# A change to a kernel

A Trainium2 kernel in raw Bass. Each change is traced through the code before it is run; then its result is given, and at the end why.

## The inputs

From the reference program:

~~~python
D_MODEL = 1024
BATCH = 1
SEQ = 256
DEPTH = 1
PLE_DIM = 256
EPS = 1e-6
ROPE_THETA = 10000.0
MOBA_HEADS = 8
MOBA_HEAD_DIM = 64
MOBA_BLOCK = 256
MOBA_TOPK = 3
MOBA_Q_CHUNK = 16
MOBA_WIDTH = MOBA_HEADS * MOBA_HEAD_DIM
MLA_HEADS = 8
MLA_Q_LORA = 256
MLA_KV_LORA = 128
MLA_NOPE_DIM = 64
MLA_ROPE_DIM = 32
MLA_V_DIM = 64
MLA_QK_DIM = MLA_NOPE_DIM + MLA_ROPE_DIM
MLA_WIDTH = MLA_HEADS * MLA_V_DIM
MLA_Q_BLOCK = 128
N_EXPERTS = 32
TOP_K = 4
D_EXPERT = 1024
SWIGLU_LIMIT = 7.0
SWIGLU_ALPHA = 1.702
EXPERT_ROW_BLOCK = 128
IN_SPLITS = (MOBA_WIDTH, MOBA_WIDTH, MOBA_WIDTH, MLA_Q_LORA, MLA_KV_LORA, MLA_ROPE_DIM, D_MODEL, D_MODEL)
D_IN = 3 * MOBA_WIDTH + MLA_Q_LORA + MLA_KV_LORA + MLA_ROPE_DIM + 2 * D_MODEL
CHUNK = 64
N_MEM = 256
MEM_HEADS = 4
MEM_HEAD_DIM = D_MODEL // MEM_HEADS
MIX_WIDTH = D_MODEL
HG_WIDTH = MIX_WIDTH // 2
HG_HEADS = 4
HG_HEAD_DIM = HG_WIDTH // HG_HEADS
SB_WIDTH = MIX_WIDTH - HG_WIDTH
SB_HEADS = 8
SB_BLOCK = 128
D_FF = 2816
def setup_inputs(seed=0):
    out = dict(first_inputs(seed))
    for name, value in second_inputs(seed + 1).items():
        if name != "x":
            out[name + "_2"] = value
    return out
def setup_inputs(seed=0):
    import zlib
    import numpy as np
    out = dict(_drawn_inputs(seed))
    spreads = {}
    factors = {'moba_q_norm': 3.197,
     'moba_k_norm': 4.007,
     'mla_q_lat_norm': 8.0,
     'mla_kv_lat_norm': 4.194,
     'mla_q_norm': 3.175,
     'mla_k_norm': 4.929,
     'b_gate_up': 8.0,
     'b_down': 8.0,
     'g_ple': 8.0,
     'ffn1_norm_2': 7.203,
     'mix_norm_2': 3.469,
     'hg_gnorm_2': 8.0,
     'sb_gnorm_2': 29.698,
     'mem_q_norm_2': 8.0,
     'mem_kv_norm_2': 8.0,
     'ffn2_norm_2': 22.838}
    for name, (base, spread) in spreads.items():
        noise = np.random.default_rng([zlib.crc32(name.encode()), seed]).standard_normal(out[name].shape)
        drawn = base * np.exp(spread * noise) if base else spread * noise
        out[name] = __import__('jax').numpy.asarray(drawn.astype(out[name].dtype))
    for name, factor in factors.items():
        out[name] = (out[name] * factor).astype(out[name].dtype)
    return out
~~~

## The kernel

This version passes the check below. Parts that the changes do not touch are left out, as marked.

~~~python
from contextlib import ExitStack
from typing import NamedTuple
import numpy as np
import concourse.bass as bass
from concourse import mybir
F32 = mybir.dt.float32
F32R = mybir.dt.float32r
BF16 = mybir.dt.bfloat16
I32 = mybir.dt.int32
ALU = mybir.AluOpType
ACT = mybir.ActivationFunctionType
AXX = mybir.AxisListType.X
S, D, EPS = 256, 1024, 1e-6
# ... lines 14 to 28 left out
    for half, cc, cs in ((32, C_RC, C_RS), (16, C_MC, C_MS)):
# ... lines 30 to 71 left out
class Plan:
    def __init__(self):
        self.parts, self.of = [], {}
        add = self.add
# ... lines 76 to 108 left out
        for x, c0 in (("hv", 1024), ("hg", 1536)):
# ... lines 110 to 118 left out
    def add(self, key, parts, expert=-1, split=True):
        self.of[key] = [len(self.parts) + i for i in range(len(parts))]
# ... lines 121 to 127 left out
    def place(self):
        self.spare = self.of["gate_up", 0][0] + NS
        ring = [i for i in range(len(self.parts)) if i != self.spare]
        self.slot, self.after, self.load_n = ({} for _ in range(3))
# ... lines 132 to 134 left out
        self.slot[self.spare], self.load_n[self.spare], self.after[self.spare] = NS, 16, self.of["out", 1][1]
    def on_vector(self, i):
        return i != self.of["ple_gate", 0][0]
class Count:
    def __init__(self, name, sem, known):
        self.name, self.sem, self.known, self.new = name, sem, known, {}
        self.last = None
    def stage(self, name):
        self.at, self.n = self.sem(f"{self.name}_{name}_done"), 0
    def now(self, *keys):
        self.n += 1
        for k in keys:
            assert k not in self.new, k
            self.new[k] = (self.at, self.n)
        self.last = self.at, self.n
        return self.at, 1
# ... lines 151 to 161 left out
def build(nc, d, out, known):
    plan = Plan()
    parts, of = plan.parts, plan.of
    with ExitStack() as ctx:
# ... lines 166 to 179 left out
        (x_t,) = place("xres", 2 * D, F32)
        xr_t, xr32 = place("xr", 4 * D, F32R, F32)
# ... lines 182 to 191 left out
        PS = ctx.enter_context(nc.psum_tensor("PS", [128, 8, 512], F32))
# ... lines 193 to 218 left out
        def rows(w, k0, nk, c0, n):
            return w[k0 * 128:(k0 + nk) * 128, c0:c0 + n].rearrange("(k p) n -> p k n", p=128)
        stat_at = [0]
        def stats(n):
            o = stat_at[0]
            stat_at[0] += n
            assert stat_at[0] <= 640
            return stat[:, o:o + n]
# ... lines 227 to 232 left out
        def hi(i):
            return held(ring_r, i, SLOT // 2)
        def lo(i):
            return held(ring_r, i, 0)
        def chunks(v, i):
            return v.rearrange("p (k n) -> p k n", k=parts[i].k)
        pe, act, dve, pool = (Count(n, sem, known.get(n)) for n in ("pe", "act", "dve", "pool"))
        def ready(i):
            if not parts[i].split:
                return loaded[plan.slot[i]], plan.load_n[i]
            return (dve if plan.on_vector(i) else pool)["lo", i]
        (x_in0, x_in1, id_in, colv_in, rowv_in, tables_in, hm_in, bgu_in, bd_in, wr_in, p_in, mem_in, final_in, out_done) = (
            sem(n + "_loaded") for n in ("x0", "x1", "ident", "colv", "rowv", "tables", "hm", "b_gu", "b_down",
                                         "w_router", "p", "mem", "final_norm", "out"))
# ... lines 247 to 249 left out
        tail = of["down", NE - 1][1]
# ... lines 251 to 257 left out
        xs = W(12096, 2, D)
        rx = stats(2)
# ... lines 260 to 276 left out
        s0 = PS[:, 4:6, :].rearrange("p b (j k) -> p (b j) k", j=4)
        yv = PS[:, 6:8, :].rearrange("p b (j q) -> p (b j) q", j=2)
        rc = bc(C(C_RC, 64).rearrange("p (h e) -> p h e", h=2), [128, 2, 16, 32], 2)
        rs = bc(C(C_RS, 64).rearrange("p (h e) -> p h e", h=2), [128, 2, 16, 32], 2)
        mc = bc(C(C_MC, 32).rearrange("p (h e) -> p h e", h=2), [128, 2, 8, 16], 2)
        ms = bc(C(C_MS, 32).rearrange("p (h e) -> p h e", h=2), [128, 2, 8, 16], 2)
        ss_a, ss_l, ss_b = stats(32), stats(4), stats(32)
        ss_q, ss_k = ss_b[:, 0:16], ss_b[:, 16:32]
# ... lines 285 to 292 stand in the diff
        PGr, PGr4 = R32(8192, 2, 256), R32(8192, 2, 4, 64)
        PGb = [B16(8704 + 512 * i, 2, 4, 128) for i in range(2)]
        PW = [R32(9728 + 256 * i, 256) for i in range(2)]
        gm, sg, uc = W(10240, 512), W(10752, 512), W(11264, 512)
        hh = gm
        HT = W(11776, 4, 128)
        YRh, YRl = R32(12288, 512), R32(12800, 512)
        BGU, R0, BD, WR = 20288, 15360, 16512, 17536
# ... lines 301 to 306 left out
        m8, nmx, sm_r = W(R0 + 400, 2, 8), stats(2), stats(2)
# ... lines 308 to 310 left out
        cs = stats(2)
# ... lines 312 to 322 left out
        normed = W(0, 2, D)
        KT, VM = 19968, 17920
        kT, vm = W(KT, 8, 256), W(VM, 2, 1024)
        mem, mem_sq, mT = W(14336, D), W(KT, D), xT
        pp = W(0, 2, 1024)
        hT = (R32(6144, 22, 256), R32(6144 + 5632, 22, 256))
# ... lines 329 to 350 left out
        lb, om, mxx, eb = stats(4), stats(4), stats(4), stats(4)
        ss_hg, ss_sb = stats(8), stats(16)
# ... lines 353 to 357 left out
        mixed = W(2048, 2, D)
        SBS = 64 ** -0.5
# ... lines 360 to 379 left out
        final_g = W(KT, 1024)
        m_mx, m_sm = [stats(2) for _ in range(4)], [stats(2) for _ in range(4)]
# ... lines 382 to 389 left out
        def tensor(e):
            def turn_pair(src, c0, m, bank, key):
                for c in range(m):
                    for h in range(2):
                        o = PS[:, bank, c * 256 + h * 128:c * 256 + h * 128 + 128]
                        t = e.transpose(o, src[:, h, (c0 + c) * 128:(c0 + c + 1) * 128], ident)
                t.then_inc(*pe.now(key))
            def tok(lT, of_w, h, o, key, chunk=None, nk=8):
                kper = nk // len(of_w)
                hs = slice(h * 128, (h + 1) * 128)
                for k in range(nk):
                    i, kk = of_w[k // kper], k % kper
                    if h == 0 and kk == 0:
                        e.wait_ge(*ready(i))
                    if chunk is not None and k % 2 == 0:
                        e.wait_ge(*dve[chunk, k // 2])
                    whi, wlo = chunks(hi(i), i), chunks(lo(i), i)
                    e.matmul(o, lT[0][:, k, hs], whi[:, kk, :], start=k == 0, stop=False, skip_group_check=True)
                    e.matmul(o, lT[0][:, k, hs], wlo[:, kk, :], start=False, stop=False, skip_group_check=True)
                    t = e.matmul(o, lT[1][:, k, hs], whi[:, kk, :], start=False, stop=k == nk - 1, skip_group_check=True)
                t.then_inc(*pe.now(key, *[("w", i) for i in of_w if h == 1]))
            def tok_part(lT, of_w, part, h, o, key, waits=()):
# ... lines 412 to 415 left out
                whi, wlo = chunks(hi(i), i), chunks(lo(i), i)
                for kk in range(nk):
                    k = part * nk + kk
                    if waits and kk % 2 == 0:
                        e.wait_ge(*waits[kk // 2])
                    if h == 0 and i == 0:
                        e.wait_ge(*dve["lo", 0, kk])
                    last = k == nk * len(of_w) - 1
                    e.matmul(o, lT[0][:, k, hs], whi[:, kk, :], start=k == 0, stop=False, skip_group_check=True)
                    e.matmul(o, lT[0][:, k, hs], wlo[:, kk, :], start=False, stop=False, skip_group_check=True)
                    t = e.matmul(o, lT[1][:, k, hs], whi[:, kk, :], start=False, stop=last, skip_group_check=True)
                t.then_inc(*pe.now(*([key] if last else [(key, part)]), *([("w", i)] if h else [])))
            def feat(rT, i, bank, key, chunk=None):
                e.wait_ge(*ready(i))
                whi, wlo = chunks(hi(i), i), chunks(lo(i), i)
                for j in range(2):
                    js, o = slice(j * 128, (j + 1) * 128), PS[:, bank, j * 256:(j + 1) * 256]
                    for k in range(8):
                        if chunk is not None and j == 0 and k % 2 == 0:
# ... lines 435 to 645 left out
            def logits(k):
                e.wait_ge(*(dve if k // 2 % 2 else act)["hT", k // 2, k % 2])
# ... lines 648 to 678 left out
            def gather(g, i, bank):
                e.wait_ge(*dve["PG", g])
                for c in range(2):
                    for h in range(2):
                        for z, half in enumerate((hnh, hnl)):
                            t = e.matmul(PS[:, bank, c * 256:(c + 1) * 256], half[:, h, 256 * i + c:256 * i + 256:2],
# ... lines 685 to 696 left out
            def gate_up(n):
# ... lines 698 to 703 left out
                for bank, c0 in ((BG, 0), (BU, DE)):
                    for hf in range(2):
                        e.matmul(PS[hf * 64:hf * 64 + 64, bank, :], one_e, bgub[0:96, c0 + hf * 512:c0 + hf * 512 + 512],
# ... lines 707 to 713 left out
                for kp in range(4):
                    if n == 0 and kp < 3:
                        gather(0, kp + 1, first_gathers[kp + 1])
                    w = of["gate_up", n][kp]
                    e.wait_ge(*ready(w))
                    if i == 0:
                        e.wait_ge(*dve["XG", g, kp])
                    for kk in range(2):
                        for bank, c0 in ((BG, 0), (BU, DE)):
                            for hf in range(2):
                                t = e.matmul(PS[hf * 64:hf * 64 + 64, bank, :],
                                             XG[g % 2][:, 2 * kp + kk, i * 64:(i + 1) * 64],
                                             chunks(raw(w), w)[:, kk, c0 + hf * 512:c0 + hf * 512 + 512], start=False,
                                             stop=kp == 3 and kk == 1, skip_group_check=True)
                    t.then_inc(*pe.now(("w", w), *([("gu", n)] if kp == 3 else [])))
            def beside(n):
# ... lines 730 to 732 left out
                if n in MEM_T:
                    j = MEM_T.index(n)
                    e.wait_ge(*dve["mem_n", j // 2])
                    for c in range(4):
                        k = 4 * (j % 2) + c
                        t = e.transpose(PS[:, BM, c * 128:(c + 1) * 128], mem[:, k * 128:(k + 1) * 128], ident)
# ... lines 739 to 750 left out
            def down(n):
                for kp in range(2):
                    if kp:
                        beside(n + 1)
                    w = of["down", n][kp]
                    if w != tail:
                        e.wait_ge(*ready(w))
                    for kk in range(4):
                        if w == tail:
                            e.wait_ge(*((tail_in[kk], 16) if kk < 3 else ready(w)))
                        for dh in range(2):
                            t = e.matmul(PS[dh * 64:dh * 64 + 64, BDN, :], HT[:, kk, kp * 64:kp * 64 + 64],
                                         chunks(raw(w), w)[:, kk, dh * 512:(dh + 1) * 512], start=kp == 0 and kk == 0,
                                         stop=kp == 1 and kk == 3, skip_group_check=True)
                    t.then_inc(*pe.now(("w", w), *([("dn", n)] if kp == 1 else [])))
            def combine(n):
                e.wait_ge(*dve["YR", n])
                for half in (YRh, YRl):
                    for h in range(2):
                        for dh in range(2):
                            p0 = dh * 64
                            t = e.matmul(PS[:, BY + 2 * h + dh, :], PW[n % 2][p0:p0 + 64, h * 128:(h + 1) * 128],
                                         half[p0:p0 + 64, :], start=False, stop=False, skip_group_check=True)
# ... lines 774 to 787 stand in the diff
                e.wait_ge(o_bias, 16)
                e.transpose(PS[:, 5, 0:16], obr, ident[0:16, 0:16]).then_inc(o_pe, 1)
                for j in range(8):
                    e.wait_ge(o_dma[j % 2], 32 * (j // 2 + 1))
                    e.wait_ge(o_v, 2 + 5 * j)
                    for i in range(2):
                        for k in range(8):
                            m = e.matmul(PS[:, 4, i * 256:(i + 1) * 256], ob[j % 2][:, i, k, :], hT32[:, k, :],
                                         start=k == 0, stop=k == 7)
                    m.then_inc(o_pe, 1)
                e.wait_ge(o_v, 2 + 5 * 8)
                for j in range(4):
                    e.wait_ge(o_dma[j % 2], 128 + 16 * (j // 2 + 1))
                    for kk in range(2):
                        for h in range(2):
                            for nb in range(2):
                                m = e.matmul(PS[:, 4 + 2 * h + nb, :], oh[:, 2 * j + kk, h * 128:(h + 1) * 128],
                                             ob2[j % 2][:, kk, nb * 512:(nb + 1) * 512],
                                             start=(j == 0 and kk == 0), stop=(j == 3 and kk == 1))
# ... lines 807 to 819 left out
            for n in range(NE):
# ... lines 821 to 830 left out
                if n == 1:
# ... lines 832 to 836 left out
                    for h in range(2):
                        for dh in range(2):
                            e.matmul(PS[:, BY + 2 * h + dh, :], cT[:, h * 128:(h + 1) * 128], bd[:, dh * 512:(dh + 1) * 512],
                                     start=True, stop=False, skip_group_check=True)
                if n:
                    e.wait_ge(*act["PW", n])
                    e.wait_ge(*dve["cs", n])
                    down(n - 1)
# ... lines 845 to 855 left out
                if n + 1 < NE:
                    if n:
                        e.wait_ge(*dve["YR", n - 1])
# ... lines 859 to 865 left out
            down(NE - 1)
            combine_last()
            pe.stage("ple")
# ... lines 869 to 876 left out
            for part in range(2):
                for h in range(2):
                    tok_part(xT, of["ple_gate", 0], part, h, PS[:, h, :], ("ple", 0, h),
                             [dve["pleT", 2 * part + i] for i in range(2)] if h == 0 else ())
            def ple_last(part, h):
                tok_part(xT, of["ple_gate", 1], part, h, PS[:, 2 + h, :], ("ple", 1, h))
            for part, h in ((0, 0), (0, 1), (1, 0)):
                ple_last(part, h)
            def ffn(f, xT):
                for blk in range(1, 11):
                    for x in ("gate", "up"):
                        if blk == 1 and x == "up":
                            e.wait_ge(*dve[f + "N", 3])
                        if blk == 2 and x == "up":
                            e.wait_ge(*act[f, "silu", 0])
                            e.wait_ge(*dve[f, "hT", 0])
                        if blk > 2:
                            e.wait_ge(*(act[f, "silu", blk - 2] if x == "gate" else dve[f, "hT", blk - 2]))
                        feat_halves(xT, of[f, x, blk][0], ffn_bank(x, blk), (f, x, blk),
                                    f + "N" if blk == 1 and x == "gate" else None)
                e.wait_ge(*dve[f, "hT", 9])
                e.wait_ge(*act[f, "silu", 10])
                for kp in range(9):
                    w = of[f, "down", kp][0]
                    e.wait_ge(*ready(w))
                    e.wait_ge(*dve[f, "hT", kp])
                    for kk, h in ((0, 0), (0, 1), (1, 0), (1, 1)):
                        c, hs = 2 * kp + kk, slice(h * 128, (h + 1) * 128)
                        for q, (z, half) in enumerate(((0, hi(w)), (0, lo(w)), (1, hi(w)))):
                            for nb in range(2):
                                t = e.matmul(PS[:, 4 + 2 * h + nb, :], hT[z][:, c, hs],
                                             chunks(half, w)[:, kk, nb * 512:(nb + 1) * 512], start=c == 0 and q == 0,
                                             stop=False, skip_group_check=True)
                    t.then_inc(*pe.now(("w", w)))
            def ffn_last(f, h, nb, end=False):
                hs = slice(h * 128, (h + 1) * 128)
                for kp in (9, 10):
                    w = of[f, "down", kp][0]
                    if h + nb == 0:
                        e.wait_ge(*ready(w))
                        e.wait_ge(*dve[f, "hT", kp])
                    for kk in range(2):
                        for z, half in ((0, hi(w)), (0, lo(w)), (1, hi(w))):
                            t = e.matmul(PS[:, 4 + 2 * h + nb, :], hT[z][:, 2 * kp + kk, hs],
                                         chunks(half, w)[:, kk, nb * 512:(nb + 1) * 512], start=False,
                                         stop=kp == 10 and kk == 1 and z == 1, skip_group_check=True)
                    if end and kp == 9:
                        t.then_inc(*pe.now(("w", w)))
                t.then_inc(*pe.now((f, "down", h, nb), *([("w", w)] if end else [])))
            def ffn_two(f):
                return [(of[f, x, 0][0], i, (f, x, 0)) for i, x in enumerate(("gate", "up"))]
            into("ple", 4, "ffn1T", xT2, ffn_two("ffn1"), lambda: ple_last(1, 1), 2)
            pe.stage("ffn1")
            ffn("ffn1", xT)
            for nb, h in ((0, 0), (0, 1), (1, 0)):
                ffn_last("ffn1", h, nb)
            into("mix", 0, "mixT", mix_xT, [(of["qf", 2 + c][0], 4 + c, ("qf", 2 + c)) for c in range(2)],
                 lambda: ffn_last("ffn1", 1, 1, True), 7)
            pe.stage("mix")
            for c in range(2):
# ... lines 937 to 1037 left out
            def out_product(kh, nb, h):
# ... lines 1039 to 1042 left out
                for kk in range(4):
                    k = 4 * kh + kk
                    if nb == 0 and h == 0 and kk % 2 == 0:
                        e.wait_ge(*dve["mixedT", k // 2])
                    whi, wlo = chunks(hi(w), w), chunks(lo(w), w)
                    e.matmul(o, xT[0][:, k, hs], whi[:, kk, :], start=k == 4, stop=False, skip_group_check=True)
                    e.matmul(o, xT[0][:, k, hs], wlo[:, kk, :], start=False, stop=False, skip_group_check=True)
                    t = e.matmul(o, xT[1][:, k, hs], whi[:, kk, :], start=False, stop=k == 3, skip_group_check=True)
# ... lines 1051 to 1061 left out
            into("mem", 0, "mem_qT", oT, [(of["mem_q", c][0], 4 + c, ("mem_q", c)) for c in range(2)],
# ... lines 1063 to 1086 left out
            e.wait_ge(*act["RS", "mem"])
# ... lines 1088 to 1097 left out
            mem_values(1)
            mem_turn(3)
            mem_values(2)
            mem_values(3)
            def mem_out(b, h):
                tok(oT, of["mem_o", b], h, PS[:, 2 * b + h, :], ("mem_o", b, h), "oT" if b + h == 0 else None)
            for b, h in ((0, 0), (0, 1), (1, 0)):
                mem_out(b, h)
            into("ffn2", 4, "ffn2T", xT, ffn_two("ffn2"), lambda: mem_out(1, 1), 2)
            pe.stage("ffn2")
            ffn("ffn2", xT2)
            for h in range(2):
                for nb in range(2):
                    ffn_last("ffn2", h, nb)
        def scalar(e):
            made = [0]
            def hi_to(i):
                while made[0] <= i:
                    j = made[0]
                    made[0] += 1
                    if parts[j].split:
                        e.wait_ge(loaded[plan.slot[j]], plan.load_n[j])
                        e.copy(hi(j), raw(j)).then_inc(*act.now(("hi", j)))
            def turned(dst, i, bank, name, from_t, key):
                e.wait_ge(*pe[from_t])
                for c in range(2):
                    t = e.activation(dst[0][:, 2 * i + c, :], PS[:, bank, c * 256:(c + 1) * 256], ACT.Identity,
                                     scale=gain(name, 2 * i + c))
                    t.then_inc(*act.now((key, i, c)))
            def squares(name, h, nb, junk=None):
                e.wait_ge(*dve["x_" + name, h, nb])
                e.activation((normed if junk is None else junk)[:, h, nb * 512:(nb + 1) * 512], x[:, h, nb * 512:(nb + 1) * 512], ACT.Square,
                             accum_out=SUMS[name][:, 2 * h + nb:2 * h + nb + 1]).then_inc(*act.now(("sq_" + name, h, nb)))
            def root(name, h, ss):
                e.wait_ge(*dve["ms_" + name, h])
                e.activation(ss[:, h:h + 1], ss[:, h:h + 1], ACT.Sqrt).then_inc(*act.now(("root_" + name, h)))
            def exps(a, scale):
                e.wait_ge(*dve[a, "max1"])
                for o in range(8):
                    e.activation(P1[:, o, :], s1[:, o, :], ACT.Exp, bias=mx_s[a][:, o:o + 1], scale=scale if a == "moba" else rq[:, o:o + 1],
                                 accum_out=sm_s[a][:, o:o + 1]).then_inc(*act.now((a, "exp1", o)))
                e.wait_ge(*dve[a, "max0"])
                for o in range(8):
                    e.activation(P0[:, o, :], s0[:, o, :], ACT.Exp, bias=mx_s[a][:, 8 + o:9 + o], scale=scale if a == "moba" else rq[:, 8 + o:9 + o],
                                 accum_out=sm_s[a][:, 8 + o:9 + o]).then_inc(*act.now((a, "exp0", o)))
# ... lines 1143 to 1157 left out
            def squares_x(h, x_in):
                e.wait_ge(x_in, 16)
                e.activation(xs[:, h, :], x[:, h, :], ACT.Square,
                             accum_out=rx[:, h:h + 1]).then_inc(*act.now(("sq_xs", h)))
            def times_rx(o, ps, h, key):
                e.activation(o, ps, ACT.Identity, scale=rx[:, h:h + 1]).then_inc(*act.now(key))
# ... lines 1164 to 1169 left out
            for k in range(parts[0].k):
                e.copy(chunks(hi(0), 0)[:, k, :], chunks(raw(0), 0)[:, k, :]).then_inc(*act.now(("hi", 0, k)))
# ... lines 1172 to 1176 left out
            e.activation(rx, rx, ACT.Sqrt).then_inc(*act.now("root_x"))
# ... lines 1178 to 1184 left out
            e.activation(W(SC, 32, 64), qk3, ACT.Square).then_inc(*act.now("sq_a"))
            hi_to(7)
            e.wait_ge(*dve["ms_a"])
            e.activation(ss_a, ss_a, ACT.Sqrt).then_inc(*act.now("root_a"))
# ... lines 1189 to 1194 left out
            for i, (c0, c1) in enumerate(((0, 256), (256, 384))):
                for h in range(2):
                    e.activation(lat[:, h, c0:c1], cc[:, h, c0:c1], ACT.Square,
                                 accum_out=ss_l[:, 2 * i + h:2 * i + h + 1]).then_inc(*act.now(("sq_l", i, h)))
            for i in range(2):
                e.wait_ge(*dve["ms_l", i])
                e.activation(ss_l[:, 2 * i:2 * i + 2], ss_l[:, 2 * i:2 * i + 2], ACT.Sqrt).then_inc(*act.now(("root_l", i)))
# ... lines 1202 to 1206 left out
            for h in range(2):
                e.wait_ge(*pe["gate", 0, h])
                e.activation(gates[:, h, 0:512], PS[:, 6 + h, :], ACT.Sigmoid,
                             scale=rx[:, h:h + 1]).then_inc(*act.now(("gate", 0, h)))
# ... lines 1211 to 1221 left out
            e.activation(W(SC, 16, 96), qb, ACT.Square).then_inc(*act.now("sq_qb"))
            hi_to(15)
            e.wait_ge(*dve["k_pe"])
            e.activation(W(SC + 1536, 16, 96), kb, ACT.Square).then_inc(*act.now("sq_kb"))
# ... lines 1226 to 1230 left out
            e.activation(ss_b, ss_b, ACT.Sqrt).then_inc(*act.now("root_b"))
            for h in range(2):
                e.wait_ge(*pe["gate", 2, h])
                e.activation(gates[:, h, 1024:1536], PS[:, 6 + h, :], ACT.Sigmoid,
                             scale=rx[:, h:h + 1]).then_inc(*act.now(("gate", 2, h)))
# ... lines 1236 to 1266 left out
            e.activation(table_out, ident[:, 0:1], ACT.Sqrt).then_inc(*act.now("table0"))
# ... lines 1268 to 1274 left out
            def x_chunks(i):
                e.wait_ge(*pe["x_t", i])
                for c in range(2):
                    e.activation(hT32[:, 2 * i + c, :], PS[:, 4 + i, c * 256:c * 256 + 256], ACT.Identity,
                                 scale=gain("g_ffn", 2 * i + c)).then_inc(*act.now(("hT", i, c)))
# ... lines 1280 to 1284 left out
            e.activation(rn, rn, ACT.Sqrt).then_inc(*act.now("root_out"))
            x_chunks(2)
            e.wait_ge(*dve["factor_out"])
            for h in range(2):
                e.activation(hnh[:, h, :], x[:, h, :], ACT.Identity, scale=rn[:, h:h + 1]).then_inc(*act.now(("hnh", h)))
# ... lines 1290 to 1292 left out
            for h in range(2):
                e.activation(coef[:, h, :], lgx[:, h, 0:32], ACT.Exp, bias=nmx[:, h:h + 1]).then_inc(*act.now(("coef", h)))
# ... lines 1295 to 1299 left out
            def rows_out(n):
                e.wait_ge(*pe["dn", n])
                e.copy(YRh, PS[:, BDN, :]).then_inc(*act.now(("YR", n)))
            def spilled(n):
                e.wait_ge(o_go["act"], 1)
                e.sem_clear(o_go["act"])
                for j in range(8):
                    e.wait_ge(o_v, 2 + 5 * j + 1)
                    e.activation(osg, ogm, ACT.Sigmoid, scale=1.702).then_inc(o_a, 1)
# ... lines 1309 to 1316 left out
            def memory_norm(h):
                e.wait_ge(mem_in, 16 * (h + 1))
                e.activation(mem_sq, mem, ACT.Square, accum_out=ss_of["mem_s"][:, h:h + 1]).then_inc(*act.now(("sq_mem_s", h)))
# ... lines 1320 to 1342 left out
            for n in range(NE):
# ... lines 1344 to 1349 left out
                e.activation(sg, gm, ACT.Sigmoid, scale=1.702).then_inc(*act.now(("sg", n)))
# ... lines 1351 to 1375 left out
            e.activation(rp, rp, ACT.Sqrt).then_inc(*act.now("root_after"))
            hi_to(of["ple_gate", 1][1])
            e.wait_ge(*dve["factor_after"])
            def ple_gate(b, h):
                e.wait_ge(*pe["ple", b, h])
                e.activation(PS[:, 2 * b + h, :], PS[:, 2 * b + h, :], ACT.Sigmoid,
                             scale=rp[:, h:h + 1]).then_inc(*act.now(("ple", b, h)))
            def factor_root(name):
                e.wait_ge(*dve["ms_" + name])
                e.activation(ss_of[name], ss_of[name], ACT.Sqrt).then_inc(*act.now("root_" + name))
# ... lines 1386 to 1405 left out
            e.activation(table_out, ident[:, 0:1], ACT.Sqrt).then_inc(*act.now("table2"))
# ... lines 1407 to 1413 left out
            def ffn(f):
                for blk in range(11):
# ... lines 1416 to 1430 left out
                    e.copy(hT[0][:, 2 * blk:2 * blk + 2, :],
                           two(PS[:, 1, :]) if blk == 0 else ffn_halves("up", blk)[0]).then_inc(*act.now((f, "hT", blk)))
                if f == "ffn1":
# ... lines 1434 to 1436 left out
                    e.activation(notb[:, :], nge, ACT.Identity, scale=1e30).then_inc(*act.now("notb"))
                e.activation(table_out, ident[:, 0:1], ACT.Sqrt).then_inc(*act.now(f + "_table"))
# ... lines 1439 to 1462 left out
            def sq_copy(c, bank):
                e.wait_ge(*pe["sqk", c])
                e.activation(sq_[:, 2 * c:2 * c + 2, :], PS[:, bank, :].rearrange("p (c t) -> p c t", c=2), ACT.Identity,
                             scale=SBS).then_inc(*act.now(("sqk", c)))
# ... lines 1467 to 1475 left out
            def sb_exp(g):
# ... lines 1477 to 1482 left out
                e.activation(l, l, ACT.Exp, scale=-1.0).then_inc(*act.now(("sb_exp", g)))
            def sb_ln(g):
                l, m, z = sb_views(g)
                e.wait_ge(*act["sb_exp", g])
                e.activation(l, l, ACT.Ln, bias=1.0).then_inc(*act.now(("sb_ln", g)))
# ... lines 1488 to 1554 left out
            e.activation(W(EEO, 16, 64), so16, ACT.Square).then_inc(*act.now("sq_sb"))
            table(ACT.Sqrt, "table_sqrt")
            hi_to(of["out2", 0][0])
            e.wait_ge(*dve["ms_sb"])
            e.activation(ss_sb, ss_sb, ACT.Sqrt).then_inc(*act.now("root_sb"))
            table(ACT.Silu, "table_silu2")
            tok_copy("hg", 1)
            table(ACT.Sqrt, "table_sqrt2")
# ... lines 1563 to 1565 left out
            e.activation(W(EO, 8, 128), PS[:, 0:2, :].rearrange("p h (g d) -> p (h g) d", g=4),
                         ACT.Square).then_inc(*act.now("sq_hg"))
            e.wait_ge(*dve["ms_hg"])
            e.activation(ss_hg, ss_hg, ACT.Sqrt).then_inc(*act.now("root_hg"))
# ... lines 1570 to 1573 left out
            for h in range(2):
                squares("mem", h, 0)
            for i in range(2):
                turned(oT, i, i, "mem_q_norm_2", ("mem_qT", i), "mem_qT")
            for h in range(2):
                squares("mem", h, 1)
            factor_root("mem")
# ... lines 1581 to 1583 left out
            factor_row("mem", 6)
            act.stage("memory")
            def mem_exps(hd):
                e.wait_ge(*dve["mem_max", hd])
                for h in range(2):
                    e.activation(m_P[:, 2 * hd + h, :], m_s[:, 2 * hd + h, :], ACT.Exp, bias=m_mx[hd][:, h:h + 1], scale=m_scale,
                                 accum_out=m_sm[hd][:, h:h + 1]).then_inc(*act.now(("mem_exp", hd, h)))
# ... lines 1591 to 1610 left out
            table(ACT.Sqrt, "table4")
            hi_to(of["mem_o", 1][1] + 1)
            for h in range(2):
                squares("ffn2", h, 0)
# ... lines 1615 to 1617 left out
            for h in range(2):
                squares("ffn2", h, 1)
            factor_root("ffn2")
            for i in (2, 3):
                turned(xT, i, 4 + i, "ffn2_norm_2", ("ffn2T", i), "ffn2T")
            hi_to(of["mem_o", 1][1] + 4)
            factor_row("ffn2", 2)
            renormed("ffn2", 4, xT2)
# ... lines 1626 to 1634 stand in the diff
                while made[0] <= i:
                    j = made[0]
                    made[0] += 1
                    if parts[j].split and plan.on_vector(j):
                        e.wait_ge(*act["hi", j])
                        e.tensor_tensor(lo(j), raw(j), hi(j).bitcast(F32), ALU.subtract).then_inc(*dve.now(("lo", j)))
            def turned(dst, i, bank, name, key):
                e.wait_ge(*act[key, i, 1])
# ... lines 1643 to 1651 left out
            def mean_square(ss, n, key):
                e.tensor_scalar(ss, ss, 1.0 / n, EPS, ALU.mult, ALU.add).then_inc(*dve.now(key))
            def inverse(ss, root):
                e.wait_ge(*act[root])
                e.reciprocal(ss, ss).then_inc(*dve.now(("inv", root)))
                e.wait_ge(*dve.last)
            def normalize(name, h, ss, src, dst, key, sums=None):
                if sums is None:
                    e.wait_ge(*act["sq_" + name, h])
                else:
                    e.wait_ge(*act["sq_" + sums, h, 1])
                    e.tensor_tensor(ss[:, h:h + 1], SUMS[sums][:, 2 * h:2 * h + 1], SUMS[sums][:, 2 * h + 1:2 * h + 2],
                                    ALU.add).then_inc(*dve.now(("sum_" + name, h)))
                    e.wait_ge(*dve.last)
                mean_square(ss[:, h:h + 1], D, ("ms_" + name, h))
                inverse(ss[:, h:h + 1], ("root_" + name, h))
                e.tensor_scalar(dst[:, h, :], src[:, h, :], ss[:, h:h + 1], None, ALU.mult).then_inc(*dve.now((key, h)))
            def head_squares(ss, v, g, dd, o, key):
# ... lines 1670 to 1672 left out
                e.tensor_reduce(ss, sq, AXX, ALU.add).then_inc(*dve.now((key, "sum")))
# ... lines 1674 to 1683 left out
            def masked_max(a, scale):
# ... lines 1685 to 1687 left out
                for n, part, of_part, c0 in (("1", s1[:, :, 128:256], s1, 0), ("0", s0, s0, 8)):
                    e.tensor_tensor(part, part, cm, ALU.add).then_inc(*dve.now((a, "mask" + n)))
                    e.wait_ge(*dve.last)
                    e.tensor_reduce(mx[:, c0:c0 + 8], of_part, AXX, ALU.max).then_inc(*dve.now((a, "top" + n)))
                    e.wait_ge(*dve.last)
                    m = mx[:, c0:c0 + 8]
                    if a == "moba":
                        t = e.tensor_scalar(m, m, -scale, None, ALU.mult)
                    else:
                        t = e.scalar_tensor_tensor(out=m, in0=m, scalar=-1.0, in1=rq[:, c0:c0 + 8], op0=ALU.mult, op1=ALU.mult)
                    t.then_inc(*dve.now((a, "max" + n)))
            def token_factor(rn, sums, key):
                e.tensor_tensor(rn, sums[:, 0:4:2], sums[:, 1:4:2], ALU.add).then_inc(*dve.now("sum_" + key))
                e.wait_ge(*dve.last)
                mean_square(rn, D, "ms_" + key)
                e.wait_ge(*act["root_" + key])
                e.reciprocal(rn, rn).then_inc(*dve.now("factor_" + key))
            def probs(a, n):
                c0, p = (0, P1) if n else (8, P0)
                sm = sm_s[a][:, c0:c0 + 8]
                e.wait_ge(*act[a, f"exp{n}", 7])
                e.reciprocal(sm, sm).then_inc(*dve.now((a, "inv", n)))
# ... lines 1710 to 1721 left out
            for k in range(parts[0].k):
                e.wait_ge(*act["hi", 0, k])
                e.tensor_tensor(chunks(lo(0), 0)[:, k, :], chunks(raw(0), 0)[:, k, :], chunks(hi(0), 0)[:, k, :].bitcast(F32),
                                ALU.subtract).then_inc(*dve.now(("lo", 0, k)))
# ... lines 1726 to 1730 left out
            mean_square(rx, D, "ms_x")
            e.wait_ge(*act["root_x"])
            e.reciprocal(rx, rx).then_inc(*dve.now("rx"))
# ... lines 1734 to 1737 left out
            mean_square(ss_a, 64, "ms_a")
            lo_to(7)
            inverse(ss_a, "root_a")
# ... lines 1741 to 1748 left out
            for i, (n, last) in enumerate(((256, 1), (128, 1))):
                e.wait_ge(*act["sq_l", i, 1])
                mean_square(ss_l[:, 2 * i:2 * i + 2], n, ("ms_l", i))
            lo_to(8)
            for i in range(2):
                inverse(ss_l[:, 2 * i:2 * i + 2], ("root_l", i))
            for h in range(2):
                for i, (c0, c1) in enumerate(((0, 256), (256, 384))):
                    t = e.tensor_scalar(lat[:, h, c0:c1], cc[:, h, c0:c1], ss_l[:, 2 * i + h:2 * i + h + 1], None, ALU.mult)
# ... lines 1758 to 1864 left out
            for p0, key in ((0, "bias_1"), (64, "bias_2")):
                e.wait_ge(*act["bias_1", 64] if p0 else act["bias_hi"])
                e.tensor_tensor(bgu[p0:96, :], bgu[p0:96, :], bgub[p0:96, :], ALU.subtract).then_inc(*dve.now((key, "rest")))
# ... lines 1868 to 1871 left out
            def x_chunks(i):
                e.wait_ge(*pe["x_t", i])
                for c in range(2):
                    e.tensor_scalar(hT32[:, 2 * i + c, :], PS[:, 4 + i, c * 256:c * 256 + 256], gain("g_ffn", 2 * i + c), None,
                                    ALU.mult).then_inc(*dve.now(("hT", i, c)))
# ... lines 1877 to 1884 left out
            def normed_rest(h, c0, c1, key):
                e.wait_ge(*act["hnh", h])
                e.scalar_tensor_tensor(out=hnl[:, h, c0:c1], in0=x[:, h, c0:c1], scalar=rn[:, h:h + 1],
                                       in1=hnh[:, h, c0:c1].bitcast(F32), op0=ALU.mult, op1=ALU.subtract).then_inc(*dve.now(key))
# ... lines 1889 to 1924 left out
            def rows_rest(n):
                e.wait_ge(*act["YR", n])
                e.tensor_tensor(YRl, PS[:, BDN, :], YRh.bitcast(F32), ALU.subtract).then_inc(*dve.now(("YR", n)))
# ... lines 1928 to 1960 left out
            def memory_norm(h):
                ss = ss_of["mem_s"][:, h:h + 1]
# ... lines 1963 to 1965 left out
                e.tensor_scalar(mem, mem, ss, None, ALU.mult).then_inc(*dve.now(("mem_n", h)))
# ... lines 1967 to 1988 left out
            e.reciprocal(sm_r, sm_r).then_inc(*dve.now("coef_i"))
# ... lines 1990 to 2048 left out
            def ple_out(b, h):
                o, r, q = x[:, h, b * 512:(b + 1) * 512], pp[:, h, b * 512:(b + 1) * 512], PS[:, 2 * b + h, :]
                e.wait_ge(*act["ple", b, h])
# ... lines 2052 to 2089 left out
            def lower_bound():
# ... lines 2091 to 2097 left out
                e.reciprocal(eb, eb).then_inc(*dve.now("lb_inv"))
# ... lines 2099 to 2102 left out
            def ffn(f):
                for blk in range(11):
# ... lines 2105 to 2123 left out
                    e.wait_ge(*act[f, "hT", blk])
                    e.wait_ge(*dve.last)
                    hv, lv = (z[:, 2 * blk:2 * blk + 2, :] for z in hT)
                    e.tensor_tensor(lv, u, hv.bitcast(F32), ALU.subtract).then_inc(*dve.now((f, "hT", blk)))
# ... lines 2128 to 2132 left out
            def ffn_out(f, after, h, nb):
                residual(after, h, nb, 4 + 2 * h + nb, (f, "down", h, nb), 0.5)
# ... lines 2135 to 2249 left out
            def out_norm(what, v, ss, s2, dst, dd, key):
                e.wait_ge(*act["sq_" + what])
                e.tensor_reduce(ss, s2, AXX, ALU.add).then_inc(*dve.now("sum_" + what))
                e.wait_ge(*dve.last)
                mean_square(ss, dd, "ms_" + what)
                inverse(ss, "root_" + what)
                e.tensor_tensor(dst, v, bc(ss, [128, 1024 // dd, dd], 2), ALU.mult).then_inc(*dve.now(key))
# ... lines 2257 to 2269 left out
            for nb, h in ((0, 0), (0, 1), (1, 0)):
                residual("mem", h, nb, 4 + 2 * nb + h, ("out2", nb, h))
            for i in range(2):
                turned(oT, i, i, "mem_q_norm_2", "mem_qT")
            residual("mem", 1, 1, 7, ("out2", 1, 1))
            factor("mem")
# ... lines 2276 to 2288 left out
            def mem_probs(hd):
                P = m_P[:, 2 * hd:2 * hd + 2, :]
                e.wait_ge(*act["mem_exp", hd, 1])
                e.reciprocal(m_sm[hd], m_sm[hd]).then_inc(*dve.now(("mem_inv", hd)))
# ... lines 2293 to 2298 left out
            e.wait_ge(*act["RS", "mem"])
# ... lines 2300 to 2317 left out
            for h in range(2):
                residual("ffn2", h, 0, h, ("mem_o", 0, h))
            lo_to(of["mem_o", 1][1] + 1)
            residual("ffn2", 0, 1, 2, ("mem_o", 1, 0))
            for i in range(2):
                turned(xT, i, 4 + i, "ffn2_norm_2", "ffn2T")
            residual("ffn2", 1, 1, 3, ("mem_o", 1, 1))
            lo_to(of["mem_o", 1][1] + 2)
            factor("ffn2")
            for i in (2, 3):
                turned(xT, i, 4 + i, "ffn2_norm_2", "ffn2T")
            lo_to(of["mem_o", 1][1] + 3)
            renormed("ffn2", 4, "ffn2_norm_2", xT2, "ffn2N")
            dve.stage("ffn2")
# ... lines 2332 to 2347 stand in the diff
            def lo_to(i):
                while made[0] <= i:
                    j = made[0]
                    made[0] += 1
                    if parts[j].split and not plan.on_vector(j):
                        e.wait_ge(*act["hi", j])
                        e.tensor_tensor(lo(j), raw(j), hi(j).bitcast(F32), ALU.subtract).then_inc(*pool.now(("lo", j)))
            pool.stage("split")
# ... lines 2356 to 2370 left out
            e.dma_start(mem, d["mem_2"][0:128, :]).then_inc(mem_in, 16)
            for g in range(NE // 4):
# ... lines 2373 to 2382 left out
                if g == 2:
                    e.wait_ge(*pe["beside", MEM_T[1]])
                    e.dma_start(mem, d["mem_2"][128:256, :]).then_inc(mem_in, 16)
            lo_to(of["ple_gate", 0][0])
            e.wait_ge(*pe["mem_scores", 3])
            e.dma_start(final_g, d["final_norm_2"].to_broadcast([128, D])).then_inc(final_in, 16)
        def sync(e):
# ... lines 2390 to 2392 left out
            def load_to(i):
                while made[0] <= i:
# ... lines 2395 to 2397 left out
                    if plan.after[j] is not None:
                        e.wait_ge(*pe["w", plan.after[j]])
                    if p.name in PACKED:
                        src = w[p.c0 // p.n].rearrange("p (k n) -> p k n", k=p.k)
                    elif p.expert < 0:
                        src = rows(w, p.k0, p.k, p.c0, p.n)
                    else:
                        src = w[p.expert][p.k0 * 128:(p.k0 + p.k) * 128, :].rearrange("(p k) n -> p k n", p=128)
                    if j == tail:
                        for k in range(3):
                            e.dma_start(chunks(raw(j), j)[:, k, :], src[:, k, :]).then_inc(tail_in[k], 16)
                        e.dma_start(chunks(raw(j), j)[:, 3, :], src[:, 3, :]).then_inc(loaded[plan.slot[j]], 16)
                    else:
                        e.dma_start(chunks(raw(j), j), src).then_inc(loaded[plan.slot[j]], 16)
            load_to(of["down", CHECK - 2][1] + NS)
# ... lines 2413 to 2429 left out
            e.wait_ge(*dve["counts"])
            most = e.value_load(cnt[0:1, 32:33], min_val=0, max_val=S)
            with e.If(most > CAP):
                e.wait_ge(*pe["comb", CHECK - 2])
                with e.Fori(0, NE) as n:
                    m = e.value_load(cnt[0:1, bass.ds(n, 1)], min_val=0, max_val=S)
                    with e.If(m > CAP):
                        spilled(n)
# ... lines 2438 to 2445 stand in the diff
            block.vector(vector)
            block.scalar(scalar)
            block.gpsimd(gpsimd)
        return {c.name: c.table() for c in (pe, act, dve, pool)}
def kernel(**inputs):
    import concourse.bacc as bacc
    from concourse.bass_utils import run_bass_kernel_spmd
    a = {k: np.asarray(v) for k, v in inputs.items()}
# ... lines 2454 to 2466 left out
    arrays["final_norm_2"] = np.ascontiguousarray(a["final_norm_2"].reshape(1, D))
    arrays["colv"] = np.ascontiguousarray(np.concatenate([a[n].reshape(-1, 128).T for n, _ in COLV], axis=1))
    arrays["rowv"] = np.ascontiguousarray(np.concatenate([a[n].reshape(1, -1) for n, _ in ROWV], axis=1))
    known = {}
    for _ in range(2):
# ... lines 2472 to 2474 left out
        out = nc.dram_tensor("out_0", (S, D), F32, kind="ExternalOutput").ap()
        known = build(nc, d, out, known)
    r = run_bass_kernel_spmd(nc, [{f"in_{n}": v for n, v in arrays.items()}], core_ids=[0])
    return r.results[0]["out_0"].reshape(1, S, D)
~~~

## The check

Each version is built for the chip and then run in the instruction-level simulator with its race detector on. The run must end, and the outputs must be finite and agree with the reference within bounds. A version can fail by a data race, a semaphore race, a deadlock, NaN or inf, wrong values, a read of memory that it has not written, or a refusal by the build. The simulator fills memory that was never written with NaN and refuses most reads of bytes that still belong to an earlier tile.

## Change 1, to the kernel above

~~~diff
--- before.py
+++ after.py
@@ -285,8 +285,11 @@
         mx_s, sm_s = {n: stats(16) for n in ("moba", "mla")}, {n: stats(16) for n in ("moba", "mla")}
         rq = stats(16)
         table_out, tables_out = stats(1), stats(12)
-        SUMS = {n: stats(4) for n in ("out", "after", "ple", "mix", "mem", "ffn2", "final")}
+        SUMS = {n: stats(4) for n in ("out", "after", "ple", "mix", "mem", "ffn2")}
         ss_of = {n: stats(2) for n in ("out", "after", "mem_s", "ple", "mix", "mem", "ffn2", "final")}
+        final_root = stats(2)
+        fs = stats(4)
+        FINAL = [[(512 * i, 512, fs[:, 2 * h + i:2 * h + i + 1]) for i in range(2)] for h in range(2)]
         hT32 = W(18240, 8, 256)
         hnl, hnh, rn = R32(0, 2, D), R32(2048, 2, D), ss_of["out"]
         XG = [W(4096, 8, 256), W(6144, 8, 256)]
@@ -774,14 +777,15 @@
                 t.then_inc(*pe.now(("comb", n)))
             def combine_last():
                 n = NE - 1
-                e.wait_ge(*dve["YR", n])
-                for dh in range(2):
-                    for h in range(2):
-                        p0 = dh * 64
-                        for half in (YRh, YRl):
+                for half in (YRh, YRl):
+                    e.wait_ge(*(act if half is YRh else dve)["YR", n])
+                    for dh in range(2):
+                        for h in range(2):
+                            p0 = dh * 64
                             t = e.matmul(PS[:, BY + 2 * h + dh, :], PW[n % 2][p0:p0 + 64, h * 128:(h + 1) * 128],
                                          half[p0:p0 + 64, :], start=False, stop=half is YRl, skip_group_check=True)
-                        t.then_inc(*pe.now(("y", h, dh)))
+                            if half is YRl:
+                                t.then_inc(*pe.now(("y", h, dh)))
             def spilled(n):
                 e.wait_ge(o_go["pe"], 1)
                 e.sem_clear(o_go["pe"])
@@ -1626,9 +1630,19 @@
             act.stage("ffn2")
             ffn("ffn2")
             for h in range(2):
-                for nb in range(2):
-                    squares("final", h, nb)
-                root("final", h, ss_of["final"])
+                for c0, n, sums in FINAL[h]:
+                    e.wait_ge(*dve["x_final", h, c0])
+                    e.activation(normed[:, h, c0:c0 + n], x[:, h, c0:c0 + n], ACT.Square, accum_out=sums).then_inc(*act.now(("sq_final", h, c0)))
+                e.wait_ge(*act.last)
+                e.wait_ge(*dve["part_final", h])
+                e.activation(final_root[:, h:h + 1], FINAL[h][-1][2], ACT.Sqrt, bias=ss_of["final"][:, h:h + 1],
+                             scale=1.0 / D).then_inc(*act.now(("root_final", h)))
+                e.wait_ge(*dve["inv_final", h])
+                e.wait_ge(*dve["gained", h])
+                e.activation(normed[:, h, 0:512], normed[:, h, 0:512], ACT.Identity,
+                             scale=ss_of["final"][:, h:h + 1]).then_inc(*act.now(("result", h)))
+                e.wait_ge(*act["result", h])
+                e.dma_start(out[h * 128:(h + 1) * 128, 0:512], normed[:, h, 0:512]).then_inc(out_done, 16)
         def vector(e):
             made = [0]
             def lo_to(i):
@@ -2332,16 +2346,25 @@
             ffn("ffn2")
             e.wait_ge(final_in, 16)
             for h in range(2):
-                for nb in range(2):
-                    ffn_out("ffn2", "final", h, nb)
-                ss = ss_of["final"][:, h:h + 1]
-                e.wait_ge(*act["sq_final", h, 1])
-                e.tensor_tensor(ss, SUMS["final"][:, 2 * h:2 * h + 1], SUMS["final"][:, 2 * h + 1:2 * h + 2],
-                                ALU.add).then_inc(*dve.now(("sum_final", h)))
+                ss, pieces = ss_of["final"][:, h:h + 1], FINAL[h]
+                for c0, n, _ in pieces:
+                    if c0 == pieces[-1][0]:
+                        for c1, _, sums in pieces[:-1]:
+                            e.wait_ge(*act["sq_final", h, c1])
+                        e.tensor_scalar(ss, pieces[0][2], 1.0 / D, EPS, ALU.mult,
+                                        ALU.add).then_inc(*dve.now(("part_final", h)))
+                    e.wait_ge(*pe["ffn2", "down", h, c0 // 512])
+                    o = x[:, h, c0:c0 + n]
+                    e.scalar_tensor_tensor(out=o, in0=PS[:, 4 + 2 * h + c0 // 512, :], scalar=0.5, in1=o,
+                                           op0=ALU.mult, op1=ALU.add).then_inc(*dve.now(("x_final", h, c0)))
+                    if c0 == 0:
+                        e.wait_ge(*act["sq_final", h, 0])
+                        e.tensor_tensor(normed[:, h, 0:512], x[:, h, 0:512], final_g[:, 0:512],
+                                        ALU.mult).then_inc(*dve.now(("gained", h)))
+                e.wait_ge(*act["root_final", h])
+                e.reciprocal(ss, final_root[:, h:h + 1]).then_inc(*dve.now(("inv_final", h)))
                 e.wait_ge(*dve.last)
-                mean_square(ss, D, ("ms_final", h))
-                inverse(ss, ("root_final", h))
-                e.scalar_tensor_tensor(out=normed[:, h, :], in0=x[:, h, :], scalar=ss, in1=final_g, op0=ALU.mult,
+                e.scalar_tensor_tensor(out=normed[:, h, 512:D], in0=x[:, h, 512:D], scalar=ss, in1=final_g[:, 512:D], op0=ALU.mult,
                                        op1=ALU.mult).then_inc(*dve.now(("result", h)))
         def gpsimd(e):
             made = [0]
@@ -2438,8 +2461,8 @@
             load_to(len(parts) - 1)
             for h in range(2):
                 e.wait_ge(*dve["result", h])
-                e.dma_start(out[h * 128:(h + 1) * 128, :], normed[:, h, :]).then_inc(out_done, 16)
-            e.wait_ge(out_done, 32)
+                e.dma_start(out[h * 128:(h + 1) * 128, 512:D], normed[:, h, 512:D]).then_inc(out_done, 16)
+            e.wait_ge(out_done, 64)
         with nc.Block() as block:
             block.sync(sync)
             block.tensor(tensor)
~~~

### Trace

**Step 1. The hunks.**
- Hunk 1: `SUMS` loses "final" (4 statistic columns). `final_root` (2) and `fs` (4) are added, and `FINAL[h]` lists `(0, 512, fs[2h])` and `(512, 512, fs[2h+1])`.
- Hunk 2: `combine_last` puts `half` outermost. It waits `act["YR", 31]` before the YRh pass and `dve["YR", 31]` before the YRl pass. Banks BY to BY+3.
- Hunk 3 (scalar tail): squares into `normed`, a square root into `final_root`, an in-place Identity on `normed[:, h, 0:512]`, and a DMA from this queue into `out[..., 0:512]`.
- Hunk 4 (vector tail): the residual is written out inline; `part_final`, `gained`, `inv_final`, and a `result` over columns 512:1024 only.
- Hunk 5 (sync): DMA of columns 512:D; `out_done` target 64.

**Step 2. Statistics space and names.** The columns change by -4 + 2 + 4 = +2 against `assert stat_at[0] <= 640`. The printed allocations come to well under half of that. The hidden ones cannot be added up, so no exact total can be formed, and growth is two columns. `squares`, `root` and `ffn_out` stay defined for other callers. The removed `squares("final")` and `ffn_out("ffn2","final")` were the printed users of `SUMS["final"]`. `FINAL` is built in `build` before the engine functions, and `out` is a parameter of `build`.

**Step 3. combine_last, data.** Does the first pass read something not yet written? YRh is written by `e.copy(YRh, PS[:, BDN, :]).then_inc(*act.now(("YR", n)))`, and the new wait names exactly that increment with n = 31. PW[1] is covered by `e.wait_ge(*act["PW", n])`, executed at n = 31 before `down(30)`, earlier on this queue. YRl is written by `rows_rest` with `dve.now(("YR", n))`, awaited before any YRl matmul. All three operands have a producer and a wait.

**Step 4. combine_last, banks.** During the YRh pass VectorE may still read `PS[:, BDN, :]` for YRl. The matmuls write BY + 2h + dh, the accumulating banks of `combine`, while `down` writes BDN with `start=True`; BDN must be separate from them for the sums to survive. Their numbers are not printed. PE and VectorE both read YRh, which conflicts with nothing.
Row tiles: dh=0 uses rows 0-63 into BY and BY+2, dh=1 uses rows 64-127 into BY+1 and BY+3, so within this function each bank is written from one row tile. The Trainium skill's PSUM page warns of two row tiles writing one bank at once; the new order does not mix them.

**Step 5. combine_last, counts.** Only YRl matmuls increment: (0,0), (1,0), (0,1), (1,1) in (h,dh). The old loop, dh outside h, gave the same order. TensorE matmuls complete in program order, so `("y", 0, 0)` follows the YRh matmul on its bank. Four keys, each once, all with `start=False`; the sum is unchanged.

**Step 6. Tail, h = 0, run by hand.**
VectorE: waits `pe["ffn2","down",0,0]`, writes x[0:512] from bank 4, increments `x_final,0,0`; waits `act["sq_final",0,0]`.
ScalarE: waits `x_final,0,0`, squares into normed[0:512], sum into fs[0], increments; then waits `x_final,0,512`.
VectorE: `gained` writes normed[0:512]; the repeated wait passes; `part_final` = fs[0]/1024 + EPS; waits PE for bank 5; writes x[512:1024] and increments.
ScalarE: squares the second half, waits `act.last`, waits `part_final`, takes the root, waits `inv_final`.
VectorE: waits `root_final`, reciprocal, waits `dve.last`, writes normed[512:D], goes to h = 1.
ScalarE: waits `gained`, Identity, waits `act["result",0]`, DMA, goes to h = 1. The trip for h = 1 repeats with banks 6 and 7. PE's `ffn_last` waits on neither tail. No cycle appears.

**Step 7. Same-engine hazards on VectorE.** Does `gained` read x[0:512] too soon after the same engine wrote it? The Trainium skill's VectorE page says the drain does not make such a read safe. Between them lies `e.wait_ge(*act["sq_final", h, 0])`, and that square itself waited for `x_final,h,0`, so the write has completed. The last instruction reads x[512:D], written two instructions earlier: `root_final` follows `sq_final,h,512`, which waited for that x. The reciprocal overwrites `ss` after `part_final`: the root waited `part_final` and read `ss` as bias, and `act["root_final", h]` precedes the overwrite.

**Step 8. normed overwritten by two engines.** ScalarE leaves squares in normed[0:512] as junk, and VectorE then overwrites it with x·g: ordered by `sq_final,h,0`. The Identity rewrites it after `dve["gained", h]`. Columns 512:D hold junk from the second square, which the root follows through `e.wait_ge(*act.last)`; VectorE's overwrite waits for the root. Each direction has a wait.

**Step 9. ScalarE operands.** `fs[2h+1]` as input is the accumulator output of the preceding instruction; the `act.last` wait stands between. Scale 1.0/D is an immediate and bias is a [128,1] fp32 column, both legal ACTIVATE forms. The value is sqrt(fs1/D + fs0/D + EPS), so EPS enters once and the reciprocal is the old factor. `scale=ss_of["final"]` is read after `inv_final`; VectorE also only reads `ss` from there. The first half is (x·g)·ss and the second x·ss·g, equal within rounding.

**Step 10. Removed residual and its waits.** The body of `residual` is left out. Its inline replacement waits for the PE key of the bank. Could an earlier reader of x still be running? Printed readers include the ffn2 squares on ScalarE; the PE transposes of x lie in left-out lines. PE reads precede `ffn_last` on its queue, and the ffn2 down products depend on `hT`, derived after those squares through the token factor. `final_g` is covered by `e.wait_ge(final_in, 16)`, ahead of `gained`.

**Step 11. Output.** Four DMAs of 16: two from ScalarE after `act["result", h]`, two from sync after `dve["result", h]`. Columns of `normed` and of `out` are disjoint. The sole printed wait is 64, the sum of all four, so no subset can meet it; the mixed order of the queues does not matter. ScalarE is an HWDGE issuer, and a plain copy is allowed there.

**Step 12. Weighing.** The riskiest new access is the in-place Identity on normed[:, h, 0:512], between a VectorE writer and a DMA reader; `e.wait_ge(*dve["gained", h])` and `e.wait_ge(*act["result", h])` close it. The early YRh pass is closed by `act["YR", n]`. What remains open is the hidden total of statistic columns and the hidden bank numbers, neither of which points to a fault. The forecast is a pass.

Verdict before the run: it passes the check (chance of passing: 90 in 100).

### Result

The version passed the check.

## Why change 1 passed

A near version failed with a data race:

~~~text
RaceCondition: Single-core race (core 0)
READ(stat0_60) without proper synchronization with prior op WRITE(stat0_60) which is Activation instruction #672, but this READ is only synchronized with Activation instructions through #671.
Prior Instruction I-12342 : ACT Activation wait:S[dve_ffn2_done]>=78 out=[dt.float32@work0_51_set+512:[[22400, 128], [1, 512]], dt.float32@stat0_60_set+210:[[640, 128], [1, 1]]] in=[dt.float32@xres0_54_set+512:[[2048, 128], [1, 512]], 0, 1, 0] func=ActivationFunctionType.Square  update:S[act_ffn2_done]++1
[cut]
~~~

From that version to this one (the hunks that bear on the fault; 2 others are left out):

~~~diff
--- before.py
+++ after.py
@@ -286,10 +286,9 @@
         rq = stats(16)
         table_out, tables_out = stats(1), stats(12)
-        SUMS = {n: stats(4) for n in ("out", "after", "ple", "mix", "mem", "ffn2", "final")}
+        SUMS = {n: stats(4) for n in ("out", "after", "ple", "mix", "mem", "ffn2")}
         ss_of = {n: stats(2) for n in ("out", "after", "mem_s", "ple", "mix", "mem", "ffn2", "final")}
         final_root = stats(2)
-        fs = stats(5)
-        FINAL = [[(512 * i, 512, fs[:, i:i + 1]) for i in range(2)],
-                 [(0, 512, fs[:, 2:3]), (512, 256, fs[:, 3:4]), (768, 256, fs[:, 4:5])]]
+        fs = stats(4)
+        FINAL = [[(512 * i, 512, fs[:, 2 * h + i:2 * h + i + 1]) for i in range(2)] for h in range(2)]
         hT32 = W(18240, 8, 256)
         hnl, hnh, rn = R32(0, 2, D), R32(2048, 2, D), ss_of["out"]
@@ -1645,4 +1634,5 @@
                     e.wait_ge(*dve["x_final", h, c0])
                     e.activation(normed[:, h, c0:c0 + n], x[:, h, c0:c0 + n], ACT.Square, accum_out=sums).then_inc(*act.now(("sq_final", h, c0)))
+                e.wait_ge(*act.last)
                 e.wait_ge(*dve["part_final", h])
                 e.activation(final_root[:, h:h + 1], FINAL[h][-1][2], ACT.Sqrt, bias=ss_of["final"][:, h:h + 1],
@@ -2362,12 +2352,9 @@
                         for c1, _, sums in pieces[:-1]:
                             e.wait_ge(*act["sq_final", h, c1])
-                        if h:
-                            e.tensor_tensor(ss, pieces[0][2], pieces[1][2], ALU.add).then_inc(*dve.now("sum_final"))
-                            e.wait_ge(*dve.last)
-                        e.tensor_scalar(ss, ss if h else pieces[0][2], 1.0 / D, EPS, ALU.mult,
+                        e.tensor_scalar(ss, pieces[0][2], 1.0 / D, EPS, ALU.mult,
                                         ALU.add).then_inc(*dve.now(("part_final", h)))
-                    e.wait_ge(*pe[("ffn2", "down", h, c0 // 512) if n == 512 else ("ffn2", "end", c0 // 256 - 2)])
+                    e.wait_ge(*pe["ffn2", "down", h, c0 // 512])
                     o = x[:, h, c0:c0 + n]
-                    e.scalar_tensor_tensor(out=o, in0=PS[:, 4 + 2 * h + c0 // 512, c0 % 512:c0 % 512 + n], scalar=0.5, in1=o,
+                    e.scalar_tensor_tensor(out=o, in0=PS[:, 4 + 2 * h + c0 // 512, :], scalar=0.5, in1=o,
                                            op0=ALU.mult, op1=ALU.add).then_inc(*dve.now(("x_final", h, c0)))
                     if c0 == 0:
~~~

The easiest place to break was the square root on ScalarE. Its input `FINAL[h][-1][2]` is the accumulator column that the Square just before it writes on the same engine. `e.wait_ge(*act.last)` makes ScalarE wait for that Square's own increment.

The near version differs here by that one line. Its other wait, `dve["part_final", h]`, cannot cover the last Square: VectorE issues `part_final` after waiting only for `pieces[:-1]`, and before it writes the last piece of x.

The message fits. The prior write is a Square with `xres0_54_set+512`, 512 wide, so h = 0 and the second piece. It writes `stat0_60_set+210`; the printed `stats` calls up to there put `fs` at 209, so 210 is `fs[1]`. The read is ordered only through #671, likely the first Square, reached through `part_final`. The cut message does not name the reader, but in the printed lines only the Sqrt for h = 0 reads `fs[1]`: VectorE reads `pieces[0][2]`, and `pieces[1][2]` only under `if h:`.

The rule: a read of what the same engine just wrote needs a wait that covers that write, directly or through another engine, or an explicit drain. It comes from the message; the Trainium skill's VectorE page measures the same staleness on trn2 for a ScalarE accumulator output used as the next op's `scale`. As the Sqrt's input it was not run on a chip.

The trace in hindsight. The forecast was right. Step 9 decided it: "the `act.last` wait stands between", with step 8 naming the same line. Step 12 ranked the in-place Identity as riskiest, whereas the near run failed at the accumulator column.

One side remark in step 2 is wrong: the removed `e.tensor_tensor` in the vector tail reads `SUMS["final"]` directly and is not named there, while the printed body of `ffn_out` shows no use of `SUMS`. That `tensor_tensor` is removed as well, so the conclusion stands. Recounted: +2 columns; the printed `stats` calls sum to 271 of 640; 4 DMAs of 16 give 64; banks 4 to 7; the y order is (0,0), (1,0), (0,1), (1,1).

Steps 3 (the calls that fill YRh and YRl for the last expert), 4 (BDN apart from BY) and 10 (earlier readers of x, the body of `residual`) rested partly on left-out lines. The pass settles the statistic total, since the build accepted it, and gives no sign of a bank clash in the simulator.

To carry over. When a ScalarE instruction reads an accumulator column that the previous ScalarE instruction writes, look for a wait that covers that very write, or an explicit drain; a wait on another engine's later step helps only if that step comes behind a wait that covers the write.
